# A change to a kernel

A Trainium2 kernel in raw Bass. Each change is traced through the code before it is run; then its result is given, and at the end why.

## The inputs

From the reference program:

~~~python
D_MODEL = 1024
BATCH = 1
SEQ = 512
DEPTH = 1
N_Q_HEADS = 8
N_KV_HEADS = 2
GROUP = N_Q_HEADS // N_KV_HEADS
HEAD_DIM = 64
ROT_DIM = HEAD_DIM // 4
ROPE_THETA = 500000.0
WINDOW = 128
ATTN_BLOCK = 128
ATTN_WIDTH = N_Q_HEADS * HEAD_DIM
KV_WIDTH = N_KV_HEADS * HEAD_DIM
HGRN_HEADS = 4
HGRN_KEY_DIM = 128
HGRN_VAL_DIM = 128
HGRN_KEY_WIDTH = HGRN_HEADS * HGRN_KEY_DIM
HGRN_WIDTH = HGRN_HEADS * HGRN_VAL_DIM
HGRN_CHUNK = 64
IN_SIZES = (ATTN_WIDTH, KV_WIDTH, KV_WIDTH,
            HGRN_KEY_WIDTH, HGRN_KEY_WIDTH, HGRN_WIDTH, HGRN_WIDTH,
            D_MODEL, D_MODEL)
IN_WIDTH = sum(IN_SIZES)
N_GROUPS = 4
EXPERTS_PER_GROUP = 8
N_EXPERTS = N_GROUPS * EXPERTS_PER_GROUP
TOP_K = 2
EXPERT_FF = 512
MOE_BLOCK = 128
NORM_EPS = 1e-6
CHUNK = 64
N_LEFT_CHUNKS = 8
BAND = (N_LEFT_CHUNKS + 1) * CHUNK
D_MIX = D_MODEL
D_ATTN = D_MIX // 2
N_HEADS = D_ATTN // HEAD_DIM
D_POOL = D_MIX - D_ATTN
POOL_WINDOWS = (2, 4, 8, 16)
N_POOL_GROUPS = len(POOL_WINDOWS)
def setup_inputs(seed=0):
    out = dict(first_inputs(seed))
    for name, value in second_inputs(seed + 1).items():
        if name != "x":
            out[name + "_2"] = value
    return out
def setup_inputs(seed=0):
    import zlib
    import numpy as np
    out = dict(_drawn_inputs(seed))
    spreads = {}
    factors = {'q_norm_w': 4.597,
     'k_norm_w': 7.335,
     'attn_sinks': 63.709,
     'hgrn_norm_w': 2.784,
     'b_router_group': 3.224,
     'q_norm_2': 7.971,
     'k_norm_2': 7.968}
    for name, (base, spread) in spreads.items():
        noise = np.random.default_rng([zlib.crc32(name.encode()), seed]).standard_normal(out[name].shape)
        drawn = base * np.exp(spread * noise) if base else spread * noise
        out[name] = __import__('jax').numpy.asarray(drawn.astype(out[name].dtype))
    for name, factor in factors.items():
        out[name] = (out[name] * factor).astype(out[name].dtype)
    return out
~~~

## The kernel

This version passes the check below. Parts that the changes do not touch are left out, as marked.

~~~python
from contextlib import ExitStack
import concourse.bass as bass
from concourse import mybir
ALU = mybir.AluOpType
ACT = mybir.ActivationFunctionType
AX = mybir.AxisListType
F32 = mybir.dt.float32
F32R = mybir.dt.float32r
I32 = mybir.dt.int32
U32 = mybir.dt.uint32
T, D, NB = 512, 1024, 4
EPS = 1e-6
# ... lines 13 to 26 left out
class Eng:
    def __init__(self, sem):
        self.sem, self.n, self.seen, self.items = sem, 0, {}, []
    def op(self, fn, *deps, inc=True):
# ... lines 31 to 33 left out
        self.items.append(("op", waits, fn, (self.sem, 1) if inc else None))
        return (self.sem, self.n) if inc else None
    def dma(self, fn, slot, *deps):
        waits = self.waits(deps)
        slot[1] += 16
        self.items.append(("op", waits, fn, (slot[0], 16)))
# ... lines 40 to 63 left out
        self.at = 0
        self.lo, self.hi = 0, 8
    def span(self, lo, hi):
        self.lo, self.hi, self.at = lo, hi, lo
    def take(self, n=1):
        for _ in range(16):
            b = self.at
            if b % n == 0 and b + n <= self.hi and not any(self.held[b:b + n]):
                break
            self.at = self.at + 1 if self.at + 1 < self.hi else self.lo
        else:
            raise ValueError("no bank is free")
        self.at = b + n if b + n < self.hi else self.lo
        return self.hold(b, n)
    def hold(self, b, n=1):
        for i in range(b, b + n):
            assert not self.held[i]
            self.held[i] = True
        return b, [self.free[b + i] for i in range(n)]
    def give(self, b, tok, n=1):
        for i in range(n):
            self.free[b + i] = tok
            self.held[b + i] = False
# ... lines 87 to 127 left out
    def take(self, key):
        u = self.taken
        assert self.plan[u][0] == key, (self.plan[u][0], key)
        self.split_to(u + self.nh)
        self.taken += 1
        _, _, kc, n = self.plan[u]
        h = self.hi[u % self.nh][:, 0:kc * n].rearrange("p (k n) -> p k n", k=kc)
        l = self.lo[u % self.nh][:, 0:kc * n].rearrange("p (k n) -> p k n", k=kc)
        return u, h, l, self.sp[u]
# ... lines 137 to 176 left out
INP = [("qa", 0, 512), ("kv", 512, 768), ("qh", 768, 1280), ("fh", 1280, 1792), ("ih", 1792, 2304),
       ("gh", 2304, 2816), ("za0", 2816, 3328), ("za1", 3328, 3840), ("zb0", 3840, 4352), ("zb1", 4352, 4864)]
# ... lines 179 to 195 left out
def program(nc, I, out):
# ... lines 197 to 203 left out
    def at(name, off, shape, dt=F32):
        n = 4
        for s in shape[1:]:
            n *= s
        o = arena + int(off * KB)
        assert o % 32 == 0 and o + n <= end, (name, off, n, end - arena)
        return nc.alloc_sbuf_tensor_at(name, shape, dt, offset=o)
    with ctx:
        def sem(name):
            return ctx.enter_context(nc.semaphore(name))
        def slot(name):
            return [sem(name), 0]
        PS = ctx.enter_context(nc.psum_tensor("PS", [128, 8, 512], F32))
# ... lines 217 to 224 left out
        x_sb = at("x_sb", 0, [128, NB, D])
        C1 = at("C1", 16, [128, NC1])
        SM = at("SM", 19.25, [128, 176])
# ... lines 228 to 231 left out
        n1c, n2c, f1c, mxc, f2c = (SM[:, 8 * i:8 * i + 8] for i in range(5))
# ... lines 233 to 237 left out
        ss4, ms4, sd4, rs4 = (SM[:, 92 + 4 * i:96 + 4 * i] for i in range(4))
# ... lines 239 to 241 left out
        wt = SM[:, 132:140]
# ... lines 243 to 246 left out
        s_pe, s_act, s_dve, s_pool, s_sp = (sem("s_" + n) for n in ("pe", "act", "dve", "pool", "sp"))
        g.pe, g.act, g.dve, g.pool, g.sp = Eng(s_pe), Eng(s_act), Eng(s_dve), Eng(s_pool), Eng(s_sp)
        g.banks = Banks()
        engs = ("pe", "act", "dve", "pool", "sp")
        wslots = [slot(f"s_w{i}") for i in range(4)]
# ... lines 252 to 258 stand in the diff
        pool = lambda *a, **k: g.pool.op(*a, **k)
        def mm(o, l, r, st, sp, *deps, inc=False):
            return pe(lambda e: e.matmul(o, l, r, start=st, stop=sp), *deps, inc=inc)
        def tr(o, i, *deps, inc=False):
            return pe(lambda e: e.transpose(o, i, ident), *deps, inc=inc)
        def tt(o, a, b, op, *deps, on=dve):
            return on(lambda e: e.tensor_tensor(o, a, b, op), *deps)
        def ts(o, a, s1, s2, op0, op1, *deps, on=dve):
            if op1 is None:
                return on(lambda e: e.tensor_scalar(o, a, s1, None, op0), *deps)
            return on(lambda e: e.tensor_scalar(o, a, s1, s2, op0, op1), *deps)
        def stt(o, a, s, b, op0, op1, *deps):
            return dve(lambda e: e.scalar_tensor_tensor(out=o, in0=a, scalar=s, in1=b, op0=op0, op1=op1), *deps)
        def af(o, i, f, *deps, scale=1.0, bias=0.0, acc=None):
            if acc is not None:
                return act(lambda e: e.activation(o, i, f, bias=bias, scale=scale, accum_out=acc), *deps)
            return act(lambda e: e.activation(o, i, f, bias=bias, scale=scale), *deps)
        def red(o, i, op, *deps):
            return dve(lambda e: e.tensor_reduce(o, i, AX.X, op), *deps)
        def cp(o, i, *deps):
            return dve(lambda e: e.tensor_copy(o, i), *deps)
        def acp(o, i, *deps):
            return act(lambda e: e.copy(o, i), *deps)
        def rcp(o, i, *deps):
            return dve(lambda e: e.reciprocal(o, i), *deps)
        def bc(a, axis, shape):
            return a.unsqueeze(axis).broadcast_to(shape)
        def hilo(h, l, src, *deps):
            a = acp(h, src, *deps)
            b = tt(l, src, h.bitcast(F32), ALU.subtract, a, *deps)
            return [a, b]
# ... lines 290 to 292 left out
        HNW = at("HNW", 30.5, [128, 128])
        POS = at("POS", 31, [128, 4], I32)
# ... lines 295 to 304 stand in the diff
        cdma(M1[:, :], I["c_m1"])
        cdma(MK[:, :], I["c_mask"])
# ... lines 307 to 331 stand in the diff
            for ui in range(nu):
                u, h, l, tok = st.take(key)
                kc = h.shape[1]
                for i in range(nbk):
                    n = h.shape[2] if orient == "a" else 512
                    fr = g.banks.hold(i)[1] if ui == 0 else None
                    o = PS[:, i, 0:n]
                    for kk in range(kc):
                        k = k0 + kk
                        s0 = ui == 0 and kk == 0
                        s1 = ui == nu - 1 and kk == kc - 1
                        dp = [tok, fr if s0 else None, xdeps[k]]
                        if orient == "a":
                            xa, xb = xh[:, k, i * 128:i * 128 + 128], xl[:, k, i * 128:i * 128 + 128]
                            mm(o, xa, h[:, kk, :], s0, False, dp)
                            mm(o, xa, l[:, kk, :], False, False)
                            t = mm(o, xb, h[:, kk, :], False, s1, inc=kk == kc - 1)
                        else:
                            wh, wl = h[:, kk, i * 128:i * 128 + 128], l[:, kk, i * 128:i * 128 + 128]
                            mm(o, wh, xh[:, k, :], s0, False, dp)
                            mm(o, wh, xl[:, k, :], False, False)
                            t = mm(o, wl, xh[:, k, :], False, s1, inc=kk == kc - 1)
                    if i == nbk - 1:
                        st.done(u, t)
                    if ui == nu - 1:
                        g.banks.give(i, evac(i, i, t))
                    g.last = t
                    yield
                k0 += kc
        def dense(*a):
            for _ in dense_steps(*a):
# ... lines 363 to 378 stand in the diff
        qT = at("qT", 108, [128, 4, T])
        kT = at("kT", 116, [128, 2, T])
# ... lines 381 to 383 left out
        attnT = at("attnT", 132, [128, 4, T])
# ... lines 385 to 387 left out
        ANG, KF, CS, SN = (at(n, 128 + 0.125 * i, [128, 4, 8]) for i, n in enumerate(("ANG", "KF", "CSt", "SNt")))
# ... lines 389 to 399 left out
        t2 = ts(CS[:, :, :], ANG[:, :, :], 1.5707963267948966, None, ALU.add, None, t)
        t2 = ts(KF[:, :, :], CS[:, :, :], 3.141592653589793, -6.283185307179586, ALU.is_gt, ALU.mult, t2)
        t2 = tt(CS[:, :, :], CS[:, :, :], KF[:, :, :], ALU.add, t2)
        t2 = ts(CS[:, :, :], CS[:, :, :], 3.1415925, -3.1415925, ALU.min, ALU.max, t2)
        t_rope = [af(SIN[:, :, :], SN[:, :, :], ACT.Sin, t), af(COS[:, :, :], CS[:, :, :], ACT.Sin, t2)]
        l0, l1 = lbr[:, 0:4], lbr[:, 4:8]
        lm, le0, le1, lsum, lb, oml = (lbs[:, 4 * i:4 * i + 4] for i in range(6))
# ... lines 407 to 414 left out
        t_lb = ts(oml, lb, -1.0, 1.0, ALU.mult, ALU.add, t)
# ... lines 416 to 431 left out
        t_at = []
        def attention():
            t_ss = []
            t_prev = [None, None]
            for i in range(NB):
                a = af(sq[:, i % 2, :], qkn[:, i, :, :].rearrange("p h d -> p (h d)"), ACT.Square, t_q, t_prev[i % 2])
                r = red(QS[:, i * 10:i * 10 + 10], sq[:, i % 2, :].rearrange("p (h d) -> p h d", h=10), ALU.add, a)
                t_prev[i % 2] = r
                t_ss.append(r)
# ... lines 441 to 452 stand in the diff
            sb_ = bc(SIN[:, :, :], 2, [128, 4, 10, 8])
            a1 = tt(R[0][:, :, :, :], x1, cb, ALU.mult, t_n, t_rope)
            a2 = tt(R[1][:, :, :, :], x2, sb_, ALU.mult, t_n, t_rope)
            a3 = tt(R[2][:, :, :, :], x2, cb, ALU.mult, t_n)
            a4 = tt(R[3][:, :, :, :], x1, sb_, ALU.mult, t_n)
# ... lines 458 to 469 stand in the diff
                    t = tr(PS[:, b, i * 128:i * 128 + 128], qkn[:, i, 2 * j:2 * j + 2, :].rearrange("p h d -> p (h d)"),
                           t_r, fr, inc=i == 3)
# ... lines 472 to 478 stand in the diff
                    t = tr(PS[:, b, i * 128:i * 128 + 128], kd[:, i, j, :], t_kd, fr, inc=i == 3)
# ... lines 480 to 486 stand in the diff
                n, j = it // 2, it % 2
                W = 256 if n else 128
                k0 = (n - 1) * 128 if n else 0
                s = sA[it % 2][:, :, 0:W]
                c = SS[:, 20 * (it % 2):20 * (it % 2) + 20]
                mx, es, l, nm = c[:, 0:4], c[:, 4:8], c[:, 8:12], c[:, 12:16]
                b, fr = g.banks.take(2)
                for par in range(2):
                    for jj in range(2):
                        pr = 2 * j + jj
# ... lines 497 to 510 left out
            def weights(st_):
                n, j, W, s, c, te = st_
                it = 2 * n + j
                t5 = tt(c[:, 8:12], c[:, 8:12], c[:, 4:8], ALU.add, te)
                t5 = rcp(c[:, 16:20], c[:, 8:12], t5)
                t6 = tt(s, s, bc(c[:, 16:20], 2, [128, 4, W]), ALU.mult, t5, te)
                ev = []
                for kb in range(W // 128):
                    b, fr = g.banks.take()
                    for hh in range(4):
                        t = tr(PS[:, b, hh * 128:hh * 128 + 128], s[:, hh, kb * 128:kb * 128 + 128], t6, fr, inc=hh == 3)
                    a = acp(pTb[it % 2][:, kb, :, :].rearrange("p h q -> p (h q)"), PS[:, b, :], t, t_pT[it % 2])
                    g.banks.give(b, a)
                    ev.append(a)
                t_sfree[it % 2] = ev
                return ev
            def values(st_, ev):
                n, j, W, s, c, te = st_
                it, nkb = 2 * n + j, W // 128
                b, fr = g.banks.take()
                for par in range(2):
                    for kb in range(nkb):
                        t = mm(PS[par * 64:par * 64 + 64, b, 0:256], vn[:, n - nkb + 1 + kb, j * 64:j * 64 + 64],
                               pTb[it % 2][:, kb, 2 * par:2 * par + 2, :].rearrange("p h q -> p (h q)"), kb == 0,
                               kb == nkb - 1, ev, t_v, fr, inc=kb == nkb - 1)
                t_pT[it % 2] = t
                a = acp(attnT[:, 2 * j:2 * j + 2, n * 128:n * 128 + 128],
# ... lines 538 to 553 stand in the diff
        def ev_qh(i, b, t):
# ... lines 555 to 579 stand in the diff
        def ev_z(i, b, t):
# ... lines 581 to 589 stand in the diff
            KE = [at("KE0", 104, [128, T]), at("KE1", 106, [128, T])]
            AT = [at("AT0", 108, [128, T]), at("AT1", 110, [128, T])]
            ho = at("ho", 112, [128, 4, NB, 128])
            St = at("St", 120, [128, 128])
            QB = at("QB", 120.5, [128, T])
            KN = at("KN", 122.5, [128, 3, 128])
            TK = nc.alloc_sbuf_tensor_at("TK", [128, T], F32, offset=spare)
            hss = at("hss", 31.5, [128, 16])
            eb = at("eb", 31.5625, [128, 4])
# ... lines 599 to 604 stand in the diff
                tk = af(E[h % 2][:, :], bb[:, h, :], ACT.Copy, t_fg[h], lns[h], t_attn, tE[h % 2], scale=-1.0, bias=1.0)
                t = dve(lambda e, h=h: e.tensor_tensor_scan(bb[:, h, :], M1[:, 256:768], kh[:, h, :], 0.0, ALU.mult, ALU.add),
                        lns[h], t_c, tk)
                tc_ = cp(kh[:, h, :], E[h % 2][:, :], tk, t)
# ... lines 609 to 615 stand in the diff
                nb = T // (2 * hw)
                bv = bb[:, h, :].rearrange("p (n w) -> p n w", w=2 * hw)
                t = tt(e_[:, :].rearrange("p (n w) -> p n w", w=2 * hw), bv,
# ... lines 619 to 637 stand in the diff
            def place(h, lv, b, t):
                av = AT[h % 2][:, :].rearrange("p (c t) -> p c t", c=4)
                a = dve(lambda e: e.copy_predicated(
                    av, bc(MK[:, lv * 128:lv * 128 + 128], 1, [128, 4, 128]),
                    PS[:, b, :].rearrange("p (c t) -> p c t", c=4)), t, tA[h % 2], t_c)
# ... lines 643 to 648 stand in the diff
                tb0 = [scans[h], kks[h]]
                t1 = af(QB[:, :], b3, ACT.Exp, tb0, s_free[0])
                bv = b3.rearrange("p (n w) -> p n w", w=128)
                t = tt(TK[:, :].rearrange("p (n w) -> p n w", w=128), bv, bv[:, :, 127:128].broadcast_to([128, 4, 128]),
# ... lines 653 to 732 stand in the diff
        WR = at("WR", 29, [128, 8, 36])
        BR = at("BR", 30.25, [128, 36])
        s_r = slot("s_r")
        g.pool.dma(lambda e: e.dma_start(n2b[:, :], I["norm2_w"].partition_broadcast(128)[:, 0, :]), s_r, g.hgrn_end,
                   t_attn, t_gs)
        g.pool.dma(lambda e: e.dma_start(WR[:, :, :], I["w_router"]), s_r)
        g.pool.dma(lambda e: e.dma_start(BR[:, :], I["b_router"].partition_broadcast(128)[:, 0, :]), s_r)
        t_r = (s_r[0], s_r[1])
        aTh, aTl = at("aTh", 96, [128, 4, T], F32R), at("aTl", 104, [128, 4, T], F32R)
        t_aT = []
        for c in range(4):
            t_aT.append(hilo(aTh[:, c, :], aTl[:, c, :], attnT[:, c, :], t_attn, g.hgrn_end))
        zr = [at(f"zr{i}", 112 + 2 * i, [128, 512]) for i in range(8)]
        mTh, mTl = at("mTh", 32, [128, 8, T], F32R), at("mTl", 48, [128, 8, T], F32R)
        s_zr = [slot(f"s_zr{i}") for i in range(8)]
        t_mT, t_zfree = [], [None] * 8
        for c in range(2):
            zl = []
            for i in range(4):
                for w in range(2):
# ... lines 753 to 758 stand in the diff
                return ta_[i]
            def ev_bh(i, b, t):
                z0, z1 = zr[2 * i][:, :], zr[2 * i + 1][:, :]
                a = tt(z1, z1, PS[:, b, :], ALU.mult, t, zl[2 * i + 1])
                s = tt(z0, z0, z1, ALU.add, a, ta_[i])
                x = hilo(mTh[:, 4 * c + i, :], mTl[:, 4 * c + i, :], z0, s, t_in_end)
                t_zfree[2 * i] = t_zfree[2 * i + 1] = x
                t_mT.append(x)
# ... lines 767 to 778 stand in the diff
            t_wo = dense(st, ("wo", c), 2, "a", mTh, mTl, t_mT, 4, ev_add(c))
        hn = at("hn", 32, [128, NB, D])
# ... lines 781 to 798 stand in the diff
                t = mm(PS[:, b, tb * 36:tb * 36 + 36], hnT[:, k, tb * 128:tb * 128 + 128], WR[:, k, :], k == 0, k == 7,
                       t_hT2, t_r, fr, inc=k == 7)
        t_lg = tt(Lg[:, :, :], PS[:, b, 0:144].rearrange("p (b n) -> p b n", b=4), bc(BR[:, :], 1, [128, 4, 36]), ALU.add, t, t_r)
        g.banks.give(b, t_lg)
        t_hs = []
        for tb in range(NB):
# ... lines 805 to 808 left out
        mst = Stream(g, wplan2, mslots, mraw, mhi, mlo, 0.25,
# ... lines 810 to 843 left out
        m2, o2, t2, to2 = first_max(l2, 8, t, dec8)
# ... lines 845 to 847 left out
        t3 = ts(den, e2, 1.0, None, ALU.add, None, t)
        t3 = rcp(den, den, t3)
        gwv = gw.rearrange("p (b k) -> p b k", k=2)
        t3 = tt(gwv[:, :, 0], gsum, den, ALU.mult, t3, t_pg)
# ... lines 852 to 858 left out
        b, fr = g.banks.take()
        for tb in range(NB):
# ... lines 861 to 888 left out
        t_rkm = ts(rkm, rkm, -1.0, None, ALU.add, None, t)
        S = [at(f"S{i}", 137.5 + 2 * i, [128, NB, 2, WIN], F32R) for i in range(2)]
# ... lines 891 to 895 left out
        HF = [at(f"HF{i}", 62 + i, [128, 256]) for i in range(2)]
        YT = [at(f"YT{i}", 109.5 + 4 * i, [128, D]) for i in range(2)]
        GT = [at(f"GT{i}", 32 + 4 * i, [128, D]) for i in range(4)]
        def experts(st, s_y, s_g, t0, t_rkm, t_idx):
# ... lines 900 to 1014 left out
            last = []
            gfree = [None] * 4
            n = 0
            xt = None
            for b in range(NB):
                for k in range(2):
                    j = 2 * b + k
                    gt = GT[n % 4]
                    t = g.pool.dma(lambda q, gt=gt, j=j: q.indirect_dma_start(
# ... lines 1024 to 1034 stand in the diff
            a = tt(rc1, rc1, rc2, ALU.mult, a, b_)
            w = tt(wt, gw, rc1, ALU.mult, a, t_gw)
            c = ts(rc2, rk, 0.0, float(WIN - 1), ALU.max, ALU.min, a)
            c = tt(rc2, rc2, ek, ALU.add, c)
            return [w, cp(SI[:, 0:8], rc2, c)]
# ... lines 1040 to 1046 stand in the diff
            s = sem(n)
            lsems.append(s)
            return s
        loop = tuple(Eng(lsem("l_" + n)) for n in engs)
        g.pe, g.act, g.dve, g.pool, g.sp = loop
        g.banks = Banks()
# ... lines 1053 to 1056 left out
        t_c = t_hs = t_gw = None
# ... lines 1058 to 1062 left out
        t_c, t_hs, t_gw = keep
# ... lines 1064 to 1066 left out
        g.pe, g.act, g.dve, g.pool, g.sp = main
        g.banks = main_banks
        st = Stream(g, wplan3, wslots, raw, hi, lo, 0.0, [mst.raw_end(i) for i in (2, 3, 4, 0)],
                    [mst.hl_end(0), mst.hl_end(1)])
        st.load_to(4)
# ... lines 1072 to 1086 stand in the diff
                    nb = (b0 - a0) // 128
                    tg_ = {}
                    def ev_g(i, b, t):
                        tg_[i] = af(sg[i][:, :], PS[:, b, :], ACT.Silu, t, t_sg[i], deps)
                        return tg_[i]
                    def ev_u(i, b, t):
# ... lines 1093 to 1095 left out
                        t_sg[i] = x
                        t_h[f] = x
                        return m
                    dense(st, (pre, "g", half, gi), 2, "b", xh, xl, t_xT, nb, ev_g)
                    dense(st, (pre, "u", half, gi), 2, "b", xh, xl, t_xT, nb, ev_u)
                for c in range(2):
# ... lines 1102 to 1115 stand in the diff
        s2 = at("s2", 128.5, [128, 4, T])
        P2 = [at(f"P2{i}", o, [128, 4, 128]) for i, o in enumerate((136.5, 138.5, 140.5, 90))]
        Bt = at("Bt", 32, [128, 8, 256])
        a2T = at("a2T", 40, [128, 4, T])
        QW = at("QW", 21, [128, 2, 64])
        QS2 = at("QS2", 21.5, [128, 64])
        PW = at("PW", 22, [128, 4, 128])
# ... lines 1123 to 1147 left out
        for w, (src, tk) in enumerate(((qn, t_q2), (kn, t_k2))):
# ... lines 1149 to 1158 left out
        for w, (src, dst, tk) in enumerate(((qn, q2T, t_q2), (kn, k2T, t_k2))):
# ... lines 1160 to 1198 left out
        t_at = []
        tsf = [t_qk, t_ss]
        tpT = None
        for qb in range(NB):
            W = (qb + 1) * 128
            Wn = min(W, 256)
            Wf = W - Wn
            for j in range(2):
# ... lines 1207 to 1236 left out
                for hh in range(4):
                    h = 4 * j + hh
                    o = PS[(h % 2) * 64:(h % 2) * 64 + 64, bo, (hh // 2) * 128:(hh // 2) * 128 + 128]
                    for kb in range(qb + 1):
                        t = mm(o, v2[:, kb, h * 64:h * 64 + 64], P2[kb][:, hh, :], kb == 0, kb == qb, ev, t_v2, fro,
                               inc=kb == qb)
                tpT = t
# ... lines 1244 to 1246 left out
                t_at.append(a)
        t_cat = [hilo(a2h[:, c, :], a2l[:, c, :], a2T[:, c, :], t_at, t_in2) for c in range(4)] + t_pool
        class Cat:
            def __init__(self, a, b):
                self.a, self.b = a, b
            def __getitem__(self, key):
# ... lines 1253 to 1275 stand in the diff
            for it in items:
                if it[0] == "op":
                    _, waits, fn, inc = it
# ... lines 1279 to 1281 left out
                    if inc:
                        ins.then_inc(*inc)
                elif it[0] == "wait":
                    for s, v in it[1]:
                        e.wait_ge(s, v)
                else:
                    _, waits, body, name = it
# ... lines 1289 to 1354 left out
    for lv in range(7):
# ... lines 1356 to 1389 left out
    I = {n: nc.dram_tensor("in_" + n, a.shape, mybir.dt.from_np(a.dtype), kind="ExternalInput").ap()
         for n, a in arrays.items()}
# ... lines 1392 to 1395 left out
~~~

## The check

Each version is built for the chip and then run in the instruction-level simulator with its race detector on. The run must end, and the outputs must be finite and agree with the reference within bounds. A version can fail by a data race, a semaphore race, a deadlock, NaN or inf, wrong values, a read of memory that it has not written, or a refusal by the build. The simulator fills memory that was never written with NaN and refuses most reads of bytes that still belong to an earlier tile.

## Change 1, to the kernel above

~~~diff
--- before.py
+++ after.py
@@ -252,7 +252,7 @@
         mslots = [slot(f"s_m{i}") for i in range(5)]
         s_const = slot("s_const")
         s_late = slot("s_late")
-        s_xin = slot("s_xin")
+        s_xin = [slot(f"s_xin{i}") for i in range(NB)]
         pe = lambda *a, **k: g.pe.op(*a, **k)
         act = lambda *a, **k: g.act.op(*a, **k)
         dve = lambda *a, **k: g.dve.op(*a, **k)
@@ -295,10 +295,12 @@
         def cdma(dst, src, s=None):
             return g.sp.dma(lambda e: e.dma_start(dst, src), s or s_const)
         for tb in range(NB):
-            cdma(x_sb[:, tb, :], I["x"][0, tb * 128:tb * 128 + 128, :], s_xin)
-        t_x = (s_xin[0], s_xin[1])
-        cdma(C1[:, :], I["c_f32"])
-        cdma(SM[:, 0:68], I["c_par"])
+            cdma(x_sb[:, tb, :], I["x"][0, tb * 128:tb * 128 + 128, :], s_xin[tb])
+        t_xin = [(q[0], q[1]) for q in s_xin]
+        s_first = slot("s_first")
+        cdma(C1[:, :], I["c_f32"], s_first)
+        cdma(SM[:, 0:68], I["c_par"], s_first)
+        t_c0 = (s_first[0], s_first[1])
         wplan, wplan2, wplan3 = make_plan(I)
         st = Stream(g, wplan, wslots[0:3], raw[0:3], hi, lo, 0.0)
         st.load_to(3)
@@ -307,25 +309,35 @@
         cdma(POS[:, :], I["positions"])
         cdma(WQK[:, :, :].rearrange("p h d -> p (h d)"), I["qk_norm"].partition_broadcast(128)[:, 0, :])
         cdma(HNW[:, :], I["hgrn_norm_w"].partition_broadcast(128)[:, 0, :])
-        t_c = (s_const[0], s_const[1])
-        def stats(xs, *deps):
-            a = [af(xs[:, tb, :], x_sb[:, tb, :], ACT.Square, *deps, acc=ss4[:, tb:tb + 1]) for tb in range(NB)]
-            b = ts(ms4, ss4, 1.0 / D, EPS, ALU.mult, ALU.add, a)
-            c = af(sd4, ms4, ACT.Sqrt, b)
-            return rcp(rs4, sd4, c), a
-        def norm_t(xs, wcol, th, tl, *deps):
-            r, a = stats(xs, *deps)
-            b = [ts(xs[:, tb, :], x_sb[:, tb, :], rs4[:, tb:tb + 1], None, ALU.mult, None, r, a) for tb in range(NB)]
+        t_c = [(s_const[0], s_const[1]), t_c0]
+        def norm_steps(xs, tx, *deps):
+            for tb in range(NB):
+                c = slice(tb, tb + 1)
+                a = af(xs[:, tb, :], x_sb[:, tb, :], ACT.Square, tx[tb], *deps, acc=ss4[:, c])
+                b = ts(ms4[:, c], ss4[:, c], 1.0 / D, EPS, ALU.mult, ALU.add, a)
+                b = af(sd4[:, c], ms4[:, c], ACT.Sqrt, b)
+                yield tb, [rcp(rs4[:, c], sd4[:, c], b), a]
+        def transposed(xs, toks, evac):
+            fr = {c: g.banks.hold(c)[1] for c in range(8)}
+            for tb in range(NB):
+                for c in range(8):
+                    t = tr(PS[:, c, tb * 128:tb * 128 + 128], xs[:, tb, c * 128:c * 128 + 128], toks[tb],
+                           fr[c] if tb == 0 else None, t_c0, inc=tb == 3)
+                    if tb == 3:
+                        fr[c] = t
+            for c in range(8):
+                g.banks.give(c, evac(c, fr[c]))
+        def norm_t(xs, wcol, th, tl, tx, *deps):
+            b = [ts(xs[:, tb, :], x_sb[:, tb, :], rs4[:, tb:tb + 1], None, ALU.mult, None, r)
+                 for tb, r in norm_steps(xs, tx, *deps)]
             toks = []
-            for c in range(8):
-                bk, fr = g.banks.take()
-                for tb in range(NB):
-                    t = tr(PS[:, bk, tb * 128:tb * 128 + 128], xs[:, tb, c * 128:c * 128 + 128], b, fr, t_c, inc=tb == 3)
-                h = af(th[:, c, :], PS[:, bk, :], ACT.Copy, t, t_c, *deps, scale=wcol[:, c:c + 1])
-                l = stt(tl[:, c, :], PS[:, bk, :], wcol[:, c:c + 1], th[:, c, :].bitcast(F32), ALU.mult, ALU.subtract,
+            def evac(c, t):
+                h = af(th[:, c, :], PS[:, c, :], ACT.Copy, t, t_c0, *deps, scale=wcol[:, c:c + 1])
+                l = stt(tl[:, c, :], PS[:, c, :], wcol[:, c:c + 1], th[:, c, :].bitcast(F32), ALU.mult, ALU.subtract,
                         h, *deps)
-                g.banks.give(bk, [h, l])
                 toks.append([h, l])
+                return [h, l]
+            transposed(xs, b, evac)
             return toks
         def dense_steps(st, key, nu, orient, xh, xl, xdeps, nbk, evac):
             k0 = 0
@@ -363,16 +375,15 @@
                 pass
             return g.last
         def interleave(main, side):
-            for _ in main:
-                next(side, None)
-            for _ in side:
-                pass
+            for n in side:
+                for _ in range(n):
+                    next(main, None)
         def chain(*gens):
             for ge in gens:
                 yield from ge
         xs = at("xs", 64, [128, NB, D])
         xTh, xTl = at("xTh", 32, [128, 8, T], F32R), at("xTl", 48, [128, 8, T], F32R)
-        t_xT = norm_t(xs, n1c, xTh, xTl, t_x)
+        t_xT = norm_t(xs, n1c, xTh, xTl, t_xin)
         t_xs_dead = t_xT
         qkn = at("qkn", 96, [128, NB, 10, 64])
         vn = at("vn", 106, [128, NB, 128])
@@ -441,12 +452,10 @@
             t = ts(QS[:, :], QS[:, :], 1.0 / 64, EPS, ALU.mult, ALU.add, t_ss)
             t = af(QS[:, :], QS[:, :], ACT.Sqrt, t)
             t = rcp(QS[:, :], QS[:, :], t)
-            yield
             t_n = []
             for i in range(NB):
                 a = tt(qkn[:, i, :, :], qkn[:, i, :, :], bc(QS[:, i * 10:i * 10 + 10], 2, [128, 10, 64]), ALU.mult, t, t_q)
                 t_n.append(tt(qkn[:, i, :, :], qkn[:, i, :, :], WQK[:, :, :], ALU.mult, a, t_c))
-            yield
             R = [at(f"R{i}", 120 + 1.25 * i, [128, 4, 10, 8]) for i in range(4)]
             x1, x2 = qkn[:, :, :, 0:8], qkn[:, :, :, 8:16]
             cb = bc(COS[:, :, :], 2, [128, 4, 10, 8])
@@ -458,12 +467,12 @@
             b1 = tt(x1, R[0][:, :, :, :], R[1][:, :, :, :], ALU.subtract, a1, a2, a4)
             b2 = tt(x2, R[2][:, :, :, :], R[3][:, :, :, :], ALU.add, a3, a4, a2)
             t_r = [b1, b2]
-            yield
             t_kd = []
             for i in range(NB):
                 for rep in range(2):
                     t_kd.append(cp(kd[:, i, :, rep * 64:rep * 64 + 64], qkn[:, i, 8:10, :], t_r))
             t_qT = []
+            yield 6
             for j in range(4):
                 b, fr = g.banks.take()
                 for i in range(NB):
@@ -472,7 +481,6 @@
                 a = acp(qT[:, j, :], PS[:, b, :], t)
                 g.banks.give(b, a)
                 t_qT.append(a)
-                yield
             for j in range(2):
                 b, fr = g.banks.take()
                 for i in range(NB):
@@ -480,7 +488,7 @@
                 a = acp(kT[:, j, :], PS[:, b, :], t, t_ss)
                 g.banks.give(b, a)
                 t_qT.append(a)
-            yield
+            yield 1
             t_sfree = [t_qT, t_qT]
             t_pT = [None, None]
             def scores(it):
@@ -538,16 +546,16 @@
                         PS[:, b, 0:256].rearrange("p (c q) -> p c q", c=2), t)
                 g.banks.give(b, a)
                 t_at.extend([a, t])
-            before = None
-            for it in range(9):
-                now = scores(it) if it < 8 else None
-                yield
-                if before:
-                    ev = weights(before)
-                    yield
-                    values(before, ev)
-                    yield
-                before = now
+            sc, ev = {}, {}
+            for it in range(10):
+                if it < 8:
+                    sc[it] = scores(it)
+                    yield 1
+                if 0 <= it - 1 < 8:
+                    ev[it - 1] = weights(sc[it - 1])
+                if it >= 2:
+                    values(sc[it - 2], ev[it - 2])
+                yield 1
         qh, bb = at("qh", 64, [128, 4, T]), at("bb", 72, [128, 4, T])
         kh, vh = at("kh", 80, [128, 4, T]), at("vh", 88, [128, NB, 512])
         t_qh, t_fg, t_vh = {}, {}, []
@@ -555,25 +563,16 @@
             t_qh[i] = af(qh[:, i, :], PS[:, b, :], ACT.Silu, t, t_xs_dead)
             return t_qh[i]
         def ev_fh(i, b, t):
-            a = af(bb[:, i, :], PS[:, b, :], ACT.Sigmoid, t, t_xs_dead)
-            t_fg[i] = ts(bb[:, i, :], bb[:, i, :], oml[:, i:i + 1], lb[:, i:i + 1], ALU.mult, ALU.add, a, t_lb)
-            return a
+            t_fg[i] = acp(bb[:, i, :], PS[:, b, :], t, t_xs_dead)
+            return t_fg[i]
         def ev_vh(i, b, t):
             t_vh.append(acp(vh[:, i, :], PS[:, b, :], t))
             return t_vh[-1]
         gs = at("gs", 124, [128, NB, 512])
         t_gs = []
         def ev_gh(i, b, t):
-            a = af(gs[:, i, :], PS[:, b, :], ACT.Silu, t, t_attn)
-            v = gs[:, i, :].rearrange("p (h v) -> p h v", h=4)
-            t_gs.append(tt(v, v, bc(HNW[:, :], 1, [128, 4, 128]), ALU.mult, a, t_c))
-            return a
-        g.banks.span(4, 8)
-        interleave(chain(dense_steps(st, "qh", 2, "b", xTh, xTl, t_xT, 4, ev_qh),
-                         dense_steps(st, "fh", 2, "b", xTh, xTl, t_xT, 4, ev_fh),
-                         dense_steps(st, "ih", 2, "a", xTh, xTl, t_xT, 4, ev_vh)), attention())
-        t_attn = list(t_at)
-        dense(st, "gh", 2, "a", xTh, xTl, t_xT, 4, ev_gh)
+            t_gs.append(acp(gs[:, i, :], PS[:, b, :], t, t_attn))
+            return t_gs[-1]
         s_z = [slot("s_z0"), slot("s_z1")]
         t_z = [None, None]
         zi = [0]
@@ -581,9 +580,15 @@
             c = zi[0]
             zi[0] += 1
             sg = stg[c % 2]
-            a = af(sg[:, :], PS[:, b, :], ACT.Sigmoid, t, t_z[c % 2])
+            a = acp(sg[:, :], PS[:, b, :], t, t_z[c % 2])
             t_z[c % 2] = g.act.dma(lambda e: e.dma_start(zsp[c, :, :], sg[:, :]), s_z[c % 2], a)
             return a
+        g.banks.span(4, 8)
+        evs = {"qh": ev_qh, "fh": ev_fh, "ih": ev_vh, "gh": ev_gh}
+        inproj = chain(*[dense_steps(st, n, 2, "a" if n in ("ih", "gh") else "b", xTh, xTl, t_xT, 4, evs.get(n, ev_z))
+                         for n, _, _ in INP[2:]])
+        interleave(inproj, attention())
+        t_attn = list(t_at)
         def hgrn():
             E = [at("E0", 96, [128, T]), at("E1", 98, [128, T])]
             QE = [at("QE0", 100, [128, T]), at("QE1", 102, [128, T])]
@@ -599,6 +604,9 @@
             z = [dve(lambda e, A=A: e.memset(A[:, :], 0.0), t_attn) for A in AT]
             t_ho = []
             tE, tQ, tK, tA = [None, None], [None, None], [None, None], [z[0], z[1]]
+            tsg = [af(bb[:, h, :], bb[:, h, :], ACT.Sigmoid, t_fg[h]) for h in range(4)]
+            for h in range(4):
+                t_fg[h] = ts(bb[:, h, :], bb[:, h, :], oml[:, h:h + 1], lb[:, h:h + 1], ALU.mult, ALU.add, tsg[h], t_lb)
             lns = [af(kh[:, h, :], bb[:, h, :], ACT.Ln, t_fg[h]) for h in range(4)]
             scans, kks = [], []
             for h in range(4):
@@ -609,7 +617,7 @@
                 tE[h % 2] = tc_
                 scans.append(t)
                 kks.append(tc_)
-            yield
+            yield 3
             def decay(h, lv, p):
                 e_ = E[p]
                 hw = 64 >> lv
@@ -619,19 +627,19 @@
                        bv[:, :, hw - 1:hw].broadcast_to([128, nb, 2 * hw]), ALU.subtract, scans[h], kks[h], tE[p])
                 t = af(e_[:, :], e_[:, :], ACT.Abs, t)
                 return af(e_[:, :], e_[:, :], ACT.Exp, t, scale=-1.0)
-            def products(h, lv, p, td):
+            def scaled(h, lv, p, td):
                 if lv == 7:
-                    qs, ks, tq, tk = qh[:, h, :], kh[:, h, :], [t_qh[h], kks[h]], None
-                else:
-                    q_, k_ = QE[p], KE[p]
-                    tq = tt(q_[:, :], qh[:, h, :], E[p][:, :], ALU.mult, td, t_qh[h], tQ[p])
-                    tk = tt(k_[:, :], kh[:, h, :], E[p][:, :], ALU.mult, td, kks[h], tK[p], on=pool)
-                    tE[p] = [tq, tk]
-                    qs, ks = q_[:, :], k_[:, :]
+                    return qh[:, h, :], kh[:, h, :], [t_qh[h], kks[h]]
+                q_, k_ = QE[p], KE[p]
+                tk = tt(k_[:, :], kh[:, h, :], E[p][:, :], ALU.mult, td, kks[h], tK[p], on=pool)
+                tq = tt(q_[:, :], qh[:, h, :], E[p][:, :], ALU.mult, td, t_qh[h], tQ[p])
+                tE[p] = [tq, tk]
+                return q_[:, :], k_[:, :], [tq, tk]
+            def products(h, lv, p, qs, ks, tq):
                 b, fr = g.banks.take()
                 for c in range(4):
                     t = mm(PS[:, b, c * 128:c * 128 + 128], ks[:, c * 128:c * 128 + 128], qs[:, c * 128:c * 128 + 128],
-                           True, True, tq, tk, fr, inc=c == 3)
+                           True, True, tq, fr, inc=c == 3)
                 if lv < 7:
                     tQ[p] = tK[p] = t
                 return b, t
@@ -643,6 +651,13 @@
                 g.banks.give(b, a)
                 tA[h % 2] = a
             s_free = [None, None, None, None]
+            hTh, hTl = at("hTh", 64, [128, 4, T], F32R), at("hTl", 72, [128, 4, T], F32R)
+            g.t_hT = []
+            def gates():
+                for i in range(NB):
+                    a = af(gs[:, i, :], gs[:, i, :], ACT.Silu, t_gs[i])
+                    v = gs[:, i, :].rearrange("p (h v) -> p h v", h=4)
+                    t_gs[i] = tt(v, v, bc(HNW[:, :], 1, [128, 4, 128]), ALU.mult, a, t_c, on=pool)
             def tail(h):
                 AH = AT[h % 2]
                 b3 = bb[:, h, :]
@@ -653,80 +668,83 @@
                        ALU.subtract, tb0, s_free[1])
                 t = af(TK[:, :], TK[:, :], ACT.Exp, t, scale=-1.0)
                 te = af(eb[:, :], bv[:, :, 127], ACT.Exp, tb0, s_free[3])
-                yield
                 t1 = tt(QB[:, :], QB[:, :], qh[:, h, :], ALU.mult, t1, on=pool)
                 t = tt(TK[:, :], TK[:, :], kh[:, h, :], ALU.mult, t, on=pool)
-                yield
+                yield 1
+                yield 1
                 b, fr = g.banks.take()
                 for c in range(3):
                     t2 = tr(PS[:, b, c * 128:c * 128 + 128], TK[:, c * 128:c * 128 + 128], t, fr, inc=c == 2)
                 a = acp(KN[:, :, :].rearrange("p c k -> p (c k)"), PS[:, b, 0:384], t2, s_free[2])
                 g.banks.give(b, a)
-                yield
+                yield 1
                 bo, fro = g.banks.take()
                 tS = s_free[3]
                 for c in range(4):
                     o = PS[:, bo, c * 128:c * 128 + 128]
                     v = vh[:, c, h * 128:h * 128 + 128]
+                    if c < 3:
+                        b, fr = g.banks.take()
+                        t3 = mm(PS[:, b, 0:128], KN[:, c, :], v, True, True, a, t_vh, fr, inc=True)
                     t = mm(o, AH[:, c * 128:c * 128 + 128], v, True, c == 0, tA[h % 2], t_vh, fro, inc=c == 0)
                     if c:
                         t = mm(o, QB[:, c * 128:c * 128 + 128], St[:, :], False, True, t1, tS, inc=True)
                     if c < 3:
-                        b, fr = g.banks.take()
-                        t3 = mm(PS[:, b, 0:128], KN[:, c, :], v, True, True, a, fr, inc=True)
                         if c == 0:
                             tS = cp(St[:, :], PS[:, b, 0:128], t3, tS, t)
                         else:
                             tS = stt(St[:, :], St[:, :], eb[:, c:c + 1], PS[:, b, 0:128], ALU.mult, ALU.add, t3, tS, te, t)
                         g.banks.give(b, tS)
-                    yield
+                    yield 1
                 tA[h % 2] = [t, tA[h % 2]]
                 hv = ho[:, h, :, :].rearrange("p c v -> p (c v)")
                 a = cp(hv, PS[:, bo, :], t)
-                g.banks.give(bo, a)
-                t4 = af(TK[:, :], hv, ACT.Square, a, t2)
-                t4 = red(hss[:, 4 * h:4 * h + 4], TK[:, :].rearrange("p (c v) -> p c v", c=4), ALU.add, t4)
+                t4 = af(TK[:, :], PS[:, bo, :], ACT.Square, t, t2)
+                g.banks.give(bo, [a, t4])
+                hs = hss[:, 4 * h:4 * h + 4]
+                t4 = red(hs, TK[:, :].rearrange("p (c v) -> p c v", c=4), ALU.add, t4)
                 s_free[0], s_free[1], s_free[2], s_free[3] = t, t4, t3, [tS, t]
-                t_ho.append([a, t4])
-                yield
-            todo = [(h, lv) for h in range(4) for lv in range(8)]
-            tails = []
-            td, pr = {}, {}
-            for i in range(len(todo) + 2):
-                if i < len(todo) and todo[i][1] < 7:
-                    td[i] = decay(*todo[i], i % 2)
-                if 0 <= i - 1 < len(todo):
-                    pr[i - 1] = products(*todo[i - 1], (i - 1) % 2, td.get(i - 1))
-                if i >= 2:
-                    place(*todo[i - 2], *pr[i - 2])
-                    if todo[i - 2][1] == 7:
-                        tails.append(tail(todo[i - 2][0]))
-                if tails and next(tails[0], 1) == 1:
-                    tails.pop(0)
-                yield
-            for q in tails:
-                for _ in q:
-                    yield
-            tQB, tKN = s_free[0], s_free[2]
-            t = ts(hss[:, :], hss[:, :], 1.0 / 128, EPS, ALU.mult, ALU.add, t_ho)
-            t = af(hss[:, :], hss[:, :], ACT.Sqrt, t)
-            t = rcp(hss[:, :], hss[:, :], t)
-            hTh, hTl = at("hTh", 64, [128, 4, T], F32R), at("hTl", 72, [128, 4, T], F32R)
-            g.t_hT = []
-            for h in range(4):
-                a = tt(ho[:, h, :, :], ho[:, h, :, :], bc(hss[:, 4 * h:4 * h + 4], 2, [128, NB, 128]), ALU.mult, t, t_ho)
-                a = tt(ho[:, h, :, :], ho[:, h, :, :], gs[:, :, h * 128:h * 128 + 128], ALU.mult, a, t_gs)
+                t4 = ts(hs, hs, 1.0 / 128, EPS, ALU.mult, ALU.add, t4)
+                t4 = af(hs, hs, ACT.Ln, t4)
+                t4 = af(hs, hs, ACT.Exp, t4, scale=-0.5)
+                a = tt(ho[:, h, :, :], ho[:, h, :, :], gs[:, :, h * 128:h * 128 + 128], ALU.mult, a, t_gs, on=pool)
+                a = tt(ho[:, h, :, :], ho[:, h, :, :], bc(hs, 2, [128, NB, 128]), ALU.mult, a, t4)
+                yield 1
+                yield 1
                 b, fr = g.banks.take()
                 for c in range(4):
                     t2 = tr(PS[:, b, c * 128:c * 128 + 128], ho[:, h, c, :], a, fr, inc=c == 3)
-                x = hilo(hTh[:, h, :], hTl[:, h, :], PS[:, b, :], t2, t_ho, scans, kks, tE, tQ, tK, tQB)
+                x = hilo(hTh[:, h, :], hTl[:, h, :], PS[:, b, :], t2, scans[h], kks[h], tE, tQ, tK, s_free)
                 g.banks.give(b, x)
                 g.t_hT.append(x)
-                yield
-            g.hgrn_end = [t_ho, g.t_hT, tE, tQ, tK, tKN, tQB, tA, s_free]
+                t_ho.append([a, t2])
+                yield 1
+            todo = [(h, lv) for h in range(4) for lv in range(8)]
+            tails = []
+            td, sc, pr = {}, {}, {}
+            for i in range(len(todo) + 3):
+                if 0 <= i - 1 < len(todo):
+                    sc[i - 1] = scaled(*todo[i - 1], (i - 1) % 2, td.get(i - 1))
+                if i < len(todo) and todo[i][1] < 7:
+                    td[i] = decay(*todo[i], i % 2)
+                if 0 <= i - 2 < len(todo):
+                    pr[i - 2] = products(*todo[i - 2], (i - 2) % 2, *sc[i - 2])
+                if i >= 3:
+                    place(*todo[i - 3], *pr[i - 3])
+                    if todo[i - 3][1] == 7:
+                        if not tails:
+                            gates()
+                        tails.append(tail(todo[i - 3][0]))
+                for q in list(tails):
+                    next(q, None)
+                yield 1
+            for q in tails:
+                yield from q
+            g.hgrn_end = [t_ho, g.t_hT, tE, tQ, tK, tA, s_free, t_gs]
             g.hTh, g.hTl = hTh, hTl
-        interleave(chain(*[dense_steps(st, n, 2, "b", xTh, xTl, t_xT, 4, ev_z) for n in ("za0", "za1", "zb0", "zb1")]),
-                   hgrn())
+        interleave(inproj, hgrn())
+        for _ in inproj:
+            pass
         t_in_end = (g.pe.sem, g.pe.n)
         g.banks.span(0, 8)
         n2b = at("n2b", 128, [128, D])
@@ -753,6 +771,7 @@
                     q = 2 * i + w
                     zl.append(g.pool.dma(lambda e, q=q, w=w, i=i, c=c: e.dma_start(zr[q][:, :], zsp[8 * w + 4 * c + i, :, :]),
                                        s_zr[q], t_z, g.hgrn_end, t_zfree[q]))
+            zl = [af(zr[q][:, :], zr[q][:, :], ACT.Sigmoid, zl[q]) for q in range(8)]
             ta_ = {}
             def ev_ba(i, b, t):
                 ta_[i] = tt(zr[2 * i][:, :], zr[2 * i][:, :], PS[:, b, :], ALU.mult, t, zl[2 * i])
@@ -767,12 +786,12 @@
                 return a
             dense(st, ("ba", c), 1, "b", aTh, aTl, t_aT, 4, ev_ba)
             dense(st, ("bh", c), 1, "b", g.hTh, g.hTl, g.t_hT, 4, ev_bh)
-        t_x2 = []
+        t_x2 = [None] * NB
         def ev_add(c):
             def f(i, b, t):
                 v = x_sb[:, i, c * 512:c * 512 + 512]
                 a = tt(v, v, PS[:, b, :], ALU.add, t)
-                t_x2.append(a)
+                t_x2[i] = a
                 return a
             return f
         for c in range(2):
@@ -781,18 +800,14 @@
         hnT = at("hnT", 48, [128, 8, T])
         hnh, hnl = at("hnh", 64, [128, NB, D], F32R), at("hnl", 80, [128, NB, D], F32R)
         Lg = at("Lg", 102, [128, 4, 36])
-        moe_free = [t_wo, g.t_hT, t_aT, t_mT, t_x2, g.hgrn_end]
-        r, a = stats(hn, moe_free)
-        t_hn = [stt(hn[:, tb, :], x_sb[:, tb, :], rs4[:, tb:tb + 1], n2b[:, :], ALU.mult, ALU.mult, r, a, t_r)
-                for tb in range(NB)]
+        moe_free = [t_wo, g.t_hT, t_aT, t_mT, g.hgrn_end]
+        t_hn = [stt(hn[:, tb, :], x_sb[:, tb, :], rs4[:, tb:tb + 1], n2b[:, :], ALU.mult, ALU.mult, r, t_r)
+                for tb, r in norm_steps(hn, t_x2, moe_free)]
         t_hT2 = []
-        for c in range(8):
-            b, fr = g.banks.take()
-            for tb in range(NB):
-                t = tr(PS[:, b, tb * 128:tb * 128 + 128], hn[:, tb, c * 128:c * 128 + 128], t_hn, fr, inc=tb == 3)
-            a = acp(hnT[:, c, :], PS[:, b, :], t, moe_free)
-            g.banks.give(b, a)
-            t_hT2.append(a)
+        def ev_hnT(c, t):
+            t_hT2.append((cp if c % 2 else acp)(hnT[:, c, :], PS[:, c, :], t, moe_free))
+            return t_hT2[-1]
+        transposed(hn, t_hn, ev_hnT)
         b, fr = g.banks.take()
         for tb in range(NB):
             for k in range(8):
@@ -1024,11 +1039,11 @@
                         gt[:, :], None, ysp[:, :], bass.IndirectOffsetOnAxis(ap=SI[:, j:j + 1], axis=0)),
                         s_g[n % 4], tY, tXG, t_idx, gfree[n % 4], t0)
                     v = x_sb[:, b, :]
-                    xt = stt(v, gt[:, :], wt[:, j:j + 1], v, ALU.mult, ALU.add, t, t_idx, last[-1:])
+                    xt = stt(v, gt[:, :], wt[:, j:j + 1], v, ALU.mult, ALU.add, t, t_idx, last[-1:] if k else None)
                     gfree[n % 4] = xt
                     last.append(xt)
                     n += 1
-            return last
+            return [last[2 * b + 1] for b in range(NB)], last
         def index(*deps):
             a = ts(rc1, rk, 0.0, None, ALU.is_ge, None, *deps)
             b_ = ts(rc2, rk, float(WIN), None, ALU.is_lt, None, *deps)
@@ -1040,7 +1055,7 @@
         s_y = [slot(f"s_y{i}") for i in range(2)]
         s_g = [slot(f"s_g{i}") for i in range(4)]
         t_idx = index(*t_e)
-        t_moe = experts(mst, s_y, s_g, [t_lg, t_hs, t_hT2, t_hn], t_rkm, t_idx)
+        t_moe, t_gth = experts(mst, s_y, s_g, [t_lg, t_hs, t_hT2, t_hn], t_rkm, t_idx)
         main, main_banks = (g.pe, g.act, g.dve, g.pool, g.sp), g.banks
         lsems = []
         def lsem(n):
@@ -1072,15 +1087,15 @@
         s_small = [mst.raw_end(1), t_lg, t_r]
         s_b = slot("s_b")
         FNB = at("FNB", 128, [128, D])
-        def ffn(pre, wcol, scale_half, deps):
+        def ffn(pre, wcol, tx, deps):
             xs = at("xs_" + pre, 32, [128, NB, D])
             xh, xl = at("xh_" + pre, 48, [128, 8, T], F32R), at("xl_" + pre, 64, [128, 8, T], F32R)
             th, tl = at("th_" + pre, 80, [128, 11, T], F32R), at("tl_" + pre, 102, [128, 11, T], F32R)
             sg = [at(f"sg{i}_" + pre, 124 + 2 * i, [128, 512]) for i in range(4)]
-            t_xT = norm_t(xs, wcol, xh, xl, deps)
+            t_xT = norm_t(xs, wcol, xh, xl, tx, deps)
             t_sg = [None] * 4
             t_dn = None
-            xt = []
+            xt = [None] * NB
             for half in range(2):
                 t_h = {}
                 for gi, (a0, b0) in enumerate(FCUTS):
@@ -1102,14 +1117,14 @@
                     def ev_d(i, b, t):
                         v = x_sb[:, i, c * 512:c * 512 + 512]
                         a = stt(v, PS[:, b, :], 0.5, v, ALU.mult, ALU.add, t)
-                        xt.append(a)
+                        xt[i] = a
                         return a
                     t_dn = dense(st, (pre, "d", half, c), 3, "a", th, tl, t_h, 4, ev_d)
-            return [xt, t_dn, t_sg]
-        t_f1 = ffn("ffn1", f1c, 0.5, [t_moe, t_rkm, t_idx])
+            return xt, [t_dn, t_sg]
+        t_x4, t_f1 = ffn("ffn1", f1c, t_moe, [t_gth, t_rkm, t_idx])
         xs = at("xs2", 32, [128, NB, D])
         xh, xl = at("xh2", 48, [128, 8, T], F32R), at("xl2", 64, [128, 8, T], F32R)
-        t_xT = norm_t(xs, mxc, xh, xl, t_f1)
+        t_xT = norm_t(xs, mxc, xh, xl, t_x4, t_f1)
         qn, kn, v2 = (at(n, 80 + 8 * i, [128, NB, 512]) for i, n in enumerate(("qn2", "kn2", "v2")))
         up = at("up", 104, [128, 4, 16 + T])
         q2T, k2T = at("q2T", 112.5, [128, 4, T]), at("k2T", 120.5, [128, 4, T])
@@ -1253,23 +1268,22 @@
                 k = key[1]
                 src, k = (self.a, k) if k < 4 else (self.b, k - 4)
                 return src[:, k, key[2]]
-        t_x3 = []
+        t_x3 = [None] * NB
         def ev_add2(c):
             def f(i, b, t):
                 v = x_sb[:, i, c * 512:c * 512 + 512]
                 a = tt(v, v, PS[:, b, :], ALU.add, t)
-                t_x3.append(a)
+                t_x3[i] = a
                 return a
             return f
         for c in range(2):
             t_wo = dense(st, ("wo2", c), 2, "a", Cat(a2h, pTh), Cat(a2l, pTl), t_cat, 4, ev_add2(c))
-        t_f2 = ffn("ffn2", f2c, 0.5, [t_x3, t_wo, t_at, tpT, t_cat, tsf])
+        t_x5, t_f2 = ffn("ffn2", f2c, t_x3, [t_wo, t_at, tpT, t_cat, tsf])
         t_fn = g.sp.dma(lambda e: e.dma_start(FNB[:, :], I["final_norm_2"].partition_broadcast(128)[:, 0, :]), s_late, t_f2)
         ot = at("ot", 32, [128, NB, D])
-        r, a = stats(ot, t_f2)
         s_o = slot("s_o")
-        for tb in range(NB):
-            t = stt(ot[:, tb, :], x_sb[:, tb, :], rs4[:, tb:tb + 1], FNB[:, :], ALU.mult, ALU.mult, r, a, t_fn)
+        for tb, r in norm_steps(ot, t_x5, t_f2):
+            t = stt(ot[:, tb, :], x_sb[:, tb, :], rs4[:, tb:tb + 1], FNB[:, :], ALU.mult, ALU.mult, r, t_fn)
             t = g.sp.dma(lambda e, tb=tb: e.dma_start(out[0, tb * 128:tb * 128 + 128, :], ot[:, tb, :]), s_o, t)
         g.sp.items.append(("wait", [t, (s_y[0][0], s_y[0][1]), (s_y[1][0], s_y[1][1]), (s_z[0][0], s_z[0][1]), (s_z[1][0], s_z[1][1])]))
         def play(e, items):
~~~

### Trace

1. Hunks in order.
- `s_xin` becomes four slots, and C1 and SM move to `s_first` (`t_c0`).
- `stats` becomes `norm_steps`, per column of ss4/ms4/sd4/rs4. `transposed` holds all eight banks.
- `interleave` now advances `main` by the count that `side` yields.
- Attention yields are renumbered and its pipeline gets one stage deeper.
- `ev_fh`, `ev_gh` and `ev_z` store raw values, with the activations moved later. One `inproj` generator feeds both interleaves.
- hgrn: `scaled` is split off, `gates` is new, `tail` normalises per head, and hTh/hTl are written early at 64/72.
- zr gets its Sigmoid after reload. `t_x2`, `t_x3`, `xt` and `t_moe` become per-block lists. `experts` returns two values.

2. Input semaphores. Each `s_xin[tb]` carries one DMA and is awaited at 16. `s_first` carries two DMAs and `t_c0` is taken after both, at 32. That is the full count, so neither DMA can stand in for the other. `ident` and `wcol` are awaited through `t_c0`, and the late constants through `t_c`, which holds both tokens.

3. `norm_steps`. For tb=0: Square waits `tx[0]` and writes xs and ss4[0]; ts, Sqrt and rcp chain on columns 0:1; the consumer waits `[rcp, a]`. tb=3 does the same on column 3. Could one token of `xt[i]` miss the c=0 half? The c=1 token is a later count of the same DVE semaphore, and VectorE is strict FIFO, so both halves are covered.

4. `transposed`. For tb=0, c=0..7, the transposes wait `fr[c]`; at tb=3 each has `inc` and stores its token. PE completes in program order, so bank c's token covers its four writes. Does a later transpose harm earlier columns? It clears has_written bits and not data, and nothing accumulates here. Evacuation of bank 0 may run while PE writes bank 1, a different bank. In `norm_t`, the stt waits `h`, so ACT and DVE reads of bank c are ordered. At all calls, dense and attention have given their banks back.

5. Emission counts. Each `dense_steps` gives 2*4=8 yields: qh 1-8, fh 9-16, ih 17-24, gh 25-32, z 33-64. Attention yields 6+1, then 2 for each of it=0..7, then 1+1: 25. So qh, fh and ih are fully emitted before `hgrn`, and `t_fg[0..3]` exist. `ev_gh` first runs at step 29, after `t_attn = list(t_at)`. `gates` runs at i=10, after 25+3+10=38 steps, so four `t_gs` exist. The plan order equals INP[2:].

6. Attention depth. `scores(2)` reuses sA[0]; `weights(0)` was emitted at it=1 and set `t_sfree[0]`. `weights(2)` at it=3 reuses pTb[0]; `values(0)` at it=2 set `t_pT[0]`. Last, it=9 runs `values(7)`. The bodies of scores are left out at 497-510; the printed tuple carries no bank.

7. hgrn pipeline. Iteration i: `scaled(i-1)`, `decay(i)`, `products(i-2)`, `place(i-3)`. For i=3, `scaled` of item 2 writes QE[0] and waits `tQ[0]` from products of item 0, emitted at i=2. `decay(3)` writes E[1] after `tE[1]` from scaled item 1, emitted at i=2. Item 7 (lv 7) touches no E and reads qh and kh after `t_qh` and `kks`. At i=34 only the place of item 31 remains. These are ordered.

8. Banks 4-7. `products` holds its new bank beside the previous one, so 2. After `place`, 1 remains, plus `bo` and a passing `b`, so 3. Tail 0 starts at i=10: KN at 12, c=0..3 at 13-16, evacuation at 17, transposes at 19. Tail 1 starts at 18 and takes KN at 20. No more than four are needed.

9. Tail overlap. Tail 1's first trip at i=18 writes QB, TK and eb with `s_free`, filled by tail 0 at i=17: `t` for QB, the red token for TK, `[tS,t]` for eb. KN uses `t3`. AT[0] is rewritten by head 2 from i=19, after `tA[0]` was extended at 17. St is rewritten only after `t`, its last reader.

10. Early hTh. hTh[:,h,:] covers exactly qh[:,h,:], and hTl[:,h,:] covers bb[:,h,:]. Are readers finished? PE's lv 7 product precedes the ho transposes in program order. QE multiplies were awaited by products, the pool QB multiply by the QB matmuls. ACT's exponentials of b3 were awaited by pool, DVE and the St updates. The `t2` wait closes the slice, and other heads keep their own slices.

11. The bank read pair. `a = cp(hv, PS[:, bo, :], t)` runs on DVE, and `t4 = af(TK[:, :], PS[:, bo, :], ACT.Square, t, t2)` on ACT. Neither waits on the other; formerly the Square read hv after `a`. "PSUM — Partial Sum Buffer" counts reads against reads on one bank and quadrant as a collision on the chip. So the hazard on silicon is real. For memory ordering the pair is two reads, both after `t`, and `give(bo, [a, t4])` guards the next writer. Whether the check's detector reports a read pair is not shown by any printed line. This stays open.

12. Rest of tail. hs has 4 columns per head: hss spans 64 bytes from 31.5 and eb starts at 31.5625 KiB, adjacent. Ln then Exp with scale -0.5 gives the reciprocal root of a positive number. Pool touches ho, gs and HNW, all SBUF. `g.hgrn_end` holds `[a, t2]`, `t_gs` and `s_free`, so reuse of 96-132 waits for readers.

13. z path. acp fills stg and DMA stores it; eight reloads go to zr; Sigmoid runs in place with `zl[q]`, q=2i+w in append order. `t_zfree` guards c=1. The ba/bh evacuations wait the new tokens.

14. Experts. At k=0 the stt has no chain, but x_sb[:, b, :] is untouched by other b. k=1 waits k=0. `last[2*b+1]` is the final write, and `t_gth` guards GT at 32-48. The loop's call at 1058-1062 is left out. The ffn2, mix and final norms wait the last matmul for region 32 and per-block tokens for x_sb. Dropping `t_x2` from `moe_free` removes no reader of the reused bytes. FNB waits `t_sg`.

15. Weighing. Every wait refers to a token emitted earlier, so no cycle is visible. Ordering, counts and banks close. The one item left is the ACT/DVE read pair on `bo`, a B if the detector flags read pairs. The riskiest new write is hTh over qh, closed by the `t2` wait. The forecast leans to a pass, with B as the main alternative.

Verdict before the run: it passes the check (chance of passing: 66 in 100).

### Result

The version failed with a data race.

~~~text
PsumBankConflict: PSUM bank conflict (core 0): Activation READ(PS) and the earlier DVE READ(PS) both use PSUM bank 6, partitions 0-31, and nothing orders them: the earlier instruction is DVE instruction #218 and engine Activation is only synchronized with DVE instructions through #216.
Prior Instruction I-5853 : DVE TensorCopy wait:S[s_pe]>=143 out=[dt.float32@ho_114_set:[[2048, 128], [1, 512]]] in=[dt.float32@PS_set+3072:[[4096, 128], [1, 512]]]  update:S[s_dve]++1
Current Instruction I-2518 : ACT Activation out=[dt.float32@TK_118_set:[[512, 128], [1, 512]]] in=[dt.float32@PS_set+3072:[[4096, 128], [1, 512]], 0, 1, 0] func=ActivationFunctionType.Square  update:S[s_act]++1
~~~

## Trying a fix

Step 11 found this pair and left it open. DVE #218, `cp(hv, PS[:, bo, :], t)`, and the ACT `Square` both read bank 6, while Activation is synchronized only through DVE #216. A repair must make the `Square` wait for `a`; its source may stay PSUM.

~~~diff
--- before.py
+++ after.py
@@ -700,5 +700,5 @@
                 hv = ho[:, h, :, :].rearrange("p c v -> p (c v)")
                 a = cp(hv, PS[:, bo, :], t)
-                t4 = af(TK[:, :], PS[:, bo, :], ACT.Square, t, t2)
+                t4 = af(TK[:, :], PS[:, bo, :], ACT.Square, t, t2, a)
                 g.banks.give(bo, [a, t4])
                 hs = hss[:, 4 * h:4 * h + 4]
~~~

The `Square` now waits for the copy's completion, so the two reads of bank `bo` cannot overlap. Token `a` is emitted one line earlier and depends only on `t`, so no cycle arises, and no space or bank count changes. The other printed PSUM evacuations by two engines, in `norm_t` and `hilo`, already chain the second read to the first. What remains is a later fault that the stop at this instruction hid. Chance of passing: 85 in 100.

The patched version passed the check.

The run confirms that one edge from `a` to the `Square` lets the whole version pass; the patched version was not run on a chip. The patch cures the fault and adds no more order than the two reads of `bo` need. It gives up only the overlap of copy and `Square`, which was the fault, and keeps the PSUM source that the change introduced. No other printed line needs the same edge. The try's "must" is too strong: the copy could instead wait for the `Square`.

## Why change 1 failed

The rule comes from the Trainium skill's page "PSUM — Partial Sum Buffer": two engines may not access one bank and quadrant at once, reads against reads included. Before the change, the `Square` read `hv` from SBUF after `a`, so DVE was the bank's only reader.

A chip would be harmed too when the reads overlap, which nothing prevents once the matmul behind `t` has finished: the page gives status 1004 and mostly wrong data for colliding readers.

The trace in hindsight. Step 11 found the exact pair, saw that "Neither waits on the other", and cited the skill page. It then set the matter aside because "Whether the check's detector reports a read pair is not shown by any printed line". The list of outcomes does not name PSUM bank conflicts, but the check runs a race detector and the cited page makes a read pair a collision, so the step should have ended as a failure.

The printed code pointed the same way. `hilo` makes its DVE read wait on `a`, and the new `evac` in `norm_t` makes `stt` wait on `h`. Only `tail` drops such an edge, and the diff of change 1 shows the old `Square` taking `hv` and `a`. Step 15 inherited the error by ranking a pair that no wait orders below a pass. The patched version passed with that one edge added.

The counts of 25 advances and 38 emission steps in step 5, the tail timing in step 8, and the `hss` and `eb` sizes in step 12 hold on recount.

To carry over. When a change moves an ACT or DVE operand from an SBUF copy back to the PSUM bank it was copied from, check for a wait between the two engines' reads. Reads of one bank and quadrant by two engines at the same time conflict, and a release that lists both tokens does not order them.
